# A change to a kernel

A Trainium2 kernel in Tile for eight cores. Each change is traced through the code before it is run; then its result is given, and at the end why.

## The inputs

From the reference program:

~~~python
D_MODEL = 2048
BATCH = 1
SEQ = 256
DEPTH = 1
N_MIXERS = 3
EPS = 1e-6
PLE_DIM = 256
D_FF = -(-8 * D_MODEL // (3 * 256)) * 256
SB_HEAD_DIM = 128
SB_HEADS = D_MODEL // SB_HEAD_DIM
Q_BLOCK = 128
S5_GROUP = 16
S5_GROUPS = D_MODEL // S5_GROUP
S5_STATE = 64
S5_CHUNK = 128
ML_HEADS = 8
ML_QK_DIM = D_MODEL // ML_HEADS // 2
ML_V_DIM = D_MODEL // ML_HEADS
ML_NQK = ML_HEADS * ML_QK_DIM
ML_IN = 2 * ML_NQK + 2 * D_MODEL + 2 * ML_HEADS
ML_CHUNK = 128
N_SB = (DEPTH + 2) // N_MIXERS
N_S5 = (DEPTH + 1) // N_MIXERS
N_ML = DEPTH // N_MIXERS
kernel_name = "hybrid_sb_s5_mlstm_trunk"
_drawn_inputs = setup_float32
def setup_float32(seed: int = 0) -> dict:
    key = jax.random.key(0)
    ks = iter(jax.random.split(key, 40))
    def nrm(shape, scale):
        return jax.random.normal(next(ks), shape, jnp.float32) * scale
    D = D_MODEL
    G, P, GS = S5_GROUPS, S5_STATE, S5_GROUP
    n_idx = jnp.arange(P, dtype=jnp.float32)
    f_bias = jnp.linspace(3.0, 6.0, ML_HEADS, dtype=jnp.float32)
    return {
        "x": nrm((BATCH, SEQ, D), 1.0),
        "p": nrm((DEPTH, BATCH, SEQ, PLE_DIM), 1.0),
        "norm_mix": 1.0 + nrm((DEPTH, D), 0.02),
        "norm_ffn": 1.0 + nrm((DEPTH, D), 0.02),
        "sb_w_in": nrm((N_SB, D, 3 * D), D ** -0.5),
        "sb_q_gain": 1.0 + nrm((N_SB, SB_HEAD_DIM), 0.02),
        "sb_k_gain": 1.0 + nrm((N_SB, SB_HEAD_DIM), 0.02),
        "sb_w_out": nrm((N_SB, D, D), D ** -0.5),
        "s5_w_in": nrm((N_S5, D, D), D ** -0.5),
        "s5_lam_re": -0.5 * jnp.exp(nrm((N_S5, G, P), 0.05)),
        "s5_lam_im": math.pi * n_idx + nrm((N_S5, G, P), 0.05),
        "s5_log_dt": jax.random.uniform(next(ks), (N_S5, G), jnp.float32, math.log(1e-3), math.log(1e-1)),
        "s5_b_re": nrm((N_S5, G, P, GS), (2 * GS) ** -0.5),
        "s5_b_im": nrm((N_S5, G, P, GS), (2 * GS) ** -0.5),
        "s5_c_re": nrm((N_S5, G, GS, P), (2 * P) ** -0.5),
        "s5_c_im": nrm((N_S5, G, GS, P), (2 * P) ** -0.5),
        "s5_d": nrm((N_S5, G, GS), 1.0),
        "s5_w_glu": nrm((N_S5, D, D), D ** -0.5),
        "s5_w_out": nrm((N_S5, D, D), D ** -0.5),
        "ml_w_in": nrm((N_ML, D, ML_IN), D ** -0.5),
        "ml_gate_bias": jnp.concatenate([jnp.zeros((ML_HEADS,), jnp.float32), f_bias])[None, :] + nrm((N_ML, 2 * ML_HEADS), 0.1),
        "ml_head_gain": 1.0 + nrm((N_ML, ML_HEADS, ML_V_DIM), 0.02),
        "ml_w_out": nrm((N_ML, D, D), D ** -0.5),
        "ffn_w_gate": nrm((DEPTH, D, D_FF), D ** -0.5),
        "ffn_w_up": nrm((DEPTH, D, D_FF), D ** -0.5),
        "ffn_w_down": nrm((DEPTH, D_FF, D), D_FF ** -0.5),
        "ple_norm": 1.0 + nrm((DEPTH, D), 0.02),
        "ple_w_gate": nrm((DEPTH, D, D), D ** -0.5),
        "ple_w_proj": nrm((DEPTH, PLE_DIM, D), PLE_DIM ** -0.5),
    }
def setup_float32(seed=0):
    import zlib
    import numpy as np
    out = dict(_drawn_inputs(seed))
    spreads = {}
    factors = {'norm_mix': 4.145, 'norm_ffn': 4.869, 'sb_q_gain': 8.0, 'sb_k_gain': 8.0, 'ple_norm': 8.0}
    for name, (base, spread) in spreads.items():
        noise = np.random.default_rng([zlib.crc32(name.encode()), seed]).standard_normal(out[name].shape)
        drawn = base * np.exp(spread * noise) if base else spread * noise
        out[name] = __import__('jax').numpy.asarray(drawn.astype(out[name].dtype))
    for name, factor in factors.items():
        out[name] = (out[name] * factor).astype(out[name].dtype)
    return out
def setup_inputs():
    return {k: jnp.asarray(v).astype(jnp.bfloat16) for k, v in setup_float32(0).items()}
~~~

## The kernel

This version passes the check below.

~~~python
import concourse.bass as bass
from concourse import mybir
BF = mybir.dt.bfloat16
F32 = mybir.dt.float32
ACT = mybir.ActivationFunctionType
OP = mybir.AluOpType
C8 = ("core_a", "core_b", "hbm")
P = 128
EPS = 1e-6
FF = 704
NEG = -1.0e30
def input_shard_spec():
    return {
        "norm_ffn": (None, C8),
        "ple_norm": (None, C8),
        "sb_w_out": (None, None, C8),
        "ffn_w_gate": (None, None, C8),
        "ffn_w_up": (None, None, C8),
        "ffn_w_down": (None, None, C8),
        "ple_w_gate": (None, None, C8),
        "ple_w_proj": (None, None, C8),
    }
def kernel(tc, ins, outs):
    nc = tc.nc
    with (
        tc.sbuf_pool(name="sb", bufs=1) as sb,
        tc.sbuf_pool(name="wk", bufs=2) as wk,
        tc.psum_pool(name="pt", bufs=1) as pt,
        tc.psum_pool(name="pm", bufs=7) as pm,
    ):
        build(tc, nc, ins, outs[0], sb, wk, pt, pm)
def build(tc, nc, ins, out, sb, wk, pt, pm):
    V, S, G, T, Q = nc.vector, nc.scalar, nc.gpsimd, nc.tensor, nc.sync
    ET = mybir.EngineType
    def bc(ap, n):
        return ap.unsqueeze(2).to_broadcast([ap.shape[0], ap.shape[1], n])
    x = ins["x"][0]
    xt2 = sb.tile([P, 2, 2048], BF, name="xt2", tag="w8")
    xt = [xt2[:, t, :] for t in range(2)]
    gn = sb.tile([16, P], BF, name="gn")
    gn2 = sb.tile([6, P], BF, name="gn2")
    xo = sb.tile([P, 2, 256], BF, name="xo")
    pin = sb.tile([P, 2, 256], BF, name="pin")
    for t in range(2):
        for h in range(2):
            Q.dma_start(out=xt[t][:, h * 1024 : (h + 1) * 1024], in_=x[t * P : (t + 1) * P, h * 1024 : (h + 1) * 1024])
    S.preload_act_table_set("natural_log_exp_and_others")
    S.dma_start(out=gn[:], in_=ins["norm_mix"][0].rearrange("(c p) -> c p", p=P))
    pid = Q.partition_id()
    off = pid * 256
    win = ins["sb_w_in"][0].rearrange("(c p) n -> p c n", p=P)
    wqkv = []
    for i, nm in enumerate(("wq", "wk_", "wv")):
        w = sb.tile([P, 16, 256], BF, name=nm, tag=f"w3_{i}")
        wqkv.append(w)
        for j in range(4):
            Q.dma_start(out=w[:, j * 4 : j * 4 + 4, :], in_=win[:, j * 4 : j * 4 + 4, bass.ds(off + 2048 * i, 256)])
        if i == 0:
            Q.dma_start(out=gn2[0:2, :], in_=ins["norm_ffn"][0].rearrange("(c p) -> c p", p=P))
            Q.dma_start(out=gn2[2:4, :], in_=ins["ple_norm"][0].rearrange("(c p) -> c p", p=P))
            Q.dma_start(out=gn2[4:5, :], in_=ins["sb_q_gain"][:, :])
            Q.dma_start(out=gn2[5:6, :], in_=ins["sb_k_gain"][:, :])
    Q.dma_start(out=xo[:], in_=x.rearrange("(t p) n -> p t n", p=P)[:, :, bass.ds(off, 256)])
    wo = sb.tile([P, 16, 256], BF, name="wo")
    wod = ins["sb_w_out"][0].rearrange("(c p) n -> p c n", p=P)
    for k in range(0, 16, 4):
        Q.dma_start(out=wo[:, k : k + 4], in_=wod[:, k : k + 4])
    gd = ins["ffn_w_gate"][0].rearrange("(c p) n -> p c n", p=P)
    ud = ins["ffn_w_up"][0].rearrange("(c p) n -> p c n", p=P)
    dd = ins["ffn_w_down"][0].rearrange("(r q) n -> q r n", q=FF)
    wgu0 = sb.tile([P, 2, 16, 256], BF, name="wgu0")
    wgu1 = sb.tile([P, 16, 2, 448], BF, name="wgu1")
    wpp = sb.tile([P, 2, 256], BF, name="wpp")
    HJ = [(j * P, min(P, FF - j * P)) for j in range(6)]
    wd = []
    pieces = []
    for i, src in enumerate((gd, ud)):
        for k in range(0, 16, 4):
            pieces.append((wgu0[:, i, k : k + 4], src[:, k : k + 4, 0:256]))
    for i, src in enumerate((gd, ud)):
        for k in range(0, 16, 3):
            e = min(16, k + 3)
            pieces.append((wgu1[:, k:e, i, :], src[:, k:e, 256:704]))
    pieces.append((pin[:], ins["p"][:].flatten_outer_dims().rearrange("(t p) n -> p t n", p=P)))
    pieces.append((wpp[:], ins["ple_w_proj"][0].rearrange("(c p) n -> p c n", p=P)))
    paced = []
    def late_tiles():
        for j, (o, n) in enumerate(HJ):
            if j % 2 == 0:
                w2 = sb.tile([P, 2, 8, 256], BF, name=f"wd{j}", tag=f"w3_{j // 2}")
            w = w2[:, j % 2]
            if j < 5:
                for r in range(0, 8, 4):
                    pieces.append((w[:, r : r + 4], dd[o : o + n, r : r + 4]))
            else:
                d2 = dd[o : o + n].rearrange("q (r b) n -> b q r n", b=2)
                for b in range(2):
                    pieces.append((w[b * 64 : b * 64 + 64, 0:4], d2[b]))
            wd.append(w)
        wpg = sb.tile([P, 16, 256], BF, name="wpg", tag="w8")
        src = ins["ple_w_gate"][0].rearrange("(c p) n -> p c n", p=P)
        for k in range(0, 16, 4):
            pieces.append((wpg[:, k : k + 4], src[:, k : k + 4]))
        return wpg
    def dep(d, on):
        tc.add_manual_dep(d.ins, on.ins.name, mybir.DependencyInfo(mybir.DependencyClass.Sync, mybir.DependencyReason.DATA), reason="pace")
    def load(n, gate=None):
        for i in range(n):
            o, s_ = pieces.pop(0)
            d = Q.dma_start(out=o, in_=s_)
            if gate is not None:
                dep(d, gate)
            elif len(paced) >= 4:
                dep(d, paced[-4])
            paced.append(d)
    ident = sb.tile([P, P], BF, name="ident")
    ones = sb.tile([P, P], BF, name="ones")
    ntri = sb.tile([P, P], BF, name="ntri")
    nones = sb.tile([P, P], BF, name="nones")
    msk = sb.tile([P, 2, P], BF, name="msk")
    on8 = sb.tile([8, P], F32, name="on8")
    zz = sb.tile([P, 512], BF, name="zz")
    mhalf = sb.tile([P, 1], F32, name="mhalf")
    V.memset(zz[:], 0.0)
    V.memset(ones[:], 1.0)
    V.memset(nones[:], -1.0)
    V.memset(msk[:], NEG)
    V.memset(on8[:], 1.0)
    V.memset(mhalf[:], -0.5)
    epst = sb.tile([P, 1], F32, name="epst")
    V.memset(epst[:], EPS)
    G.affine_select(out=ident[:], in_=ones[:], pattern=[[-1, P]], compare_op=OP.is_equal, fill=0.0, base=0, channel_multiplier=1)
    G.affine_select(out=ntri[:], in_=nones[:], pattern=[[-1, P]], compare_op=OP.is_gt, fill=0.0, base=0, channel_multiplier=1)
    G.affine_select(out=msk[:], in_=msk[:], pattern=[[0, 2], [-1, P]], compare_op=OP.is_ge, fill=0.0, base=0, channel_multiplier=1)
    def two(shape, dt, nm):
        return [sb.tile(shape, dt, name=f"{nm}{t}") for t in range(2)]
    mo, eo = two([P, 256], BF, "mo"), two([P, 8, 256], BF, "eo")
    m1, e1 = two([P, 256], BF, "m1"), sb.tile([P, 2, 8, 256], BF, name="e1")
    s1, es1 = two([1, P], F32, "s1"), two([8, P], F32, "es1")
    mh = [sb.tile([n, 2, P], BF, name=f"mh{i}") for i, n in enumerate((P, P, P, P, P, 64))]
    eh = [sb.tile([P, 8 if i < 5 else 9, 2, P], BF, name=f"eh{i}") for i in range(6)]
    m2, e2 = two([P, 256], BF, "m2"), two([P, 8, 256], BF, "e2")
    s2, es2 = two([P, 1], F32, "s2"), two([P, 8, 1], F32, "es2")
    mf, ef = two([P, 256], BF, "mf"), two([P, 8, 256], BF, "ef")
    allb = [b[:] for l in (eo, es1, eh, e2, es2, ef, [e1]) for b in l]
    with (
        tc.collective(replica_groups=[list(range(8))], shared_outs=allb, sems=len(allb) + 3) as cc,
        tc.manual_schedule(engines={ET.PE, ET.Activation, ET.DVE, ET.Pool, ET.SP}),
    ):
        semi = iter(cc.sems)
        def send(dst, src, pat="R p f -> S p R f"):
            s = next(semi)
            n = cc.remote_dma_broadcast_einops(dst, src, remote_sem=s, repeat=pat)
            cc.wait_inc(s, n, acquire=[dst])
        def warm(n, w=512):
            ps = pt.tile([P, 512], F32, name="warm", tag="tp")
            for i in range(n):
                T.matmul(ps[:, 0:w], zz[:, 0:P], zz[:, 0:w], start=True, stop=True)
        def bank(nm):
            return pm.tile([P, 512], F32, name=nm, tag="mm")
        warm(7)
        hT = sb.tile([P, 16, 256], BF, name="hT", tag="hT")
        em = sb.tile([P, 2], F32, name="em")
        r0 = sb.tile([P, 2], F32, name="r0")
        ssx = sb.tile([P, 2], F32, name="ssx")
        dem = sb.tile([P, 2, P], BF, name="dem")
        sqx = sb.tile([P, 2048], BF, name="sqx", tag="sqx")
        gT = sb.tile([P, 22], F32, name="gT")
        gqk = sb.tile([P, 1], F32, name="gqk")
        def gains(src, o, n):
            pg = pt.tile([P, 1024], BF, name="pg", tag="tp")
            T.transpose(pg[:, 0:n], src[:], ident[0:n, 0:n])
            V.tensor_copy(gT[:, o : o + n], pg[:, 0:n])
        def xsq(t):
            S.activation(out=sqx[:], in_=xt[t], func=ACT.Square, accum_out=ssx[:, t : t + 1])
        mx = sb.tile([P, 2], F32, name="mx")
        def xt_mm(t, hf):
            ps = pm.tile([P, 8, P], BF, name="psx", tag="mm")
            for c in range(8):
                k = hf * 8 + c
                T.transpose(ps[:, c, :], xt[t][:, k * P : (k + 1) * P], ident[:])
            return ps
        def xt_out(t, hf, ps, n):
            V.tensor_tensor(out=hT[:, hf * 8 : hf * 8 + n, t * P : (t + 1) * P], in0=ps[:, 0:n], in1=bc(gT[:, hf * 8 : hf * 8 + n], P), op=OP.mult)
            for c in range(n, 8):
                k = hf * 8 + c
                S.mul(out=hT[:, k, t * P : (t + 1) * P], in_=ps[:, c, :], mul=gT[:, k : k + 1])
        def xstat(t):
            V.tensor_scalar(out=mx[:, t : t + 1], in0=ssx[:, t : t + 1], scalar1=1.0 / 2048, scalar2=EPS, op0=OP.mult, op1=OP.add)
            V.tensor_scalar(out=em[:, t : t + 1], in0=mx[:, t : t + 1], scalar1=EPS, scalar2=None, op0=OP.mult)
            V.tensor_scalar(out=dem[:, t, :], in0=ident[:], scalar1=em[:, t : t + 1], scalar2=None, op0=OP.mult)
        def xrow(t):
            S.activation(out=r0[:, t : t + 1], in_=mx[:, t : t + 1], func=ACT.Ln)
            S.activation(out=r0[:, t : t + 1], in_=r0[:, t : t + 1], func=ACT.Exp, scale=-0.5)
        ps = xt_mm(0, 0)
        gains(gn, 0, 16)
        xt_out(0, 0, ps, 5)
        xt_out(0, 1, xt_mm(0, 1), 5)
        xsq(0)
        ps2 = [xt_mm(1, 0), xt_mm(1, 1)]
        for hf in range(2):
            xt_out(1, hf, ps2[hf], 8)
        xstat(0)
        qkT = sb.tile([P, 2, 2, 2, P], F32, name="qkT", tag="sqx")
        qT, kT = qkT[:, 0], qkT[:, 1]
        sqq = sb.tile([P, 2, 2, P], BF, name="sqq")
        sqk = sb.tile([P, 2, 2, P], BF, name="sqk")
        fq = sb.tile([P, 2, 2, P], F32, name="fq")
        fk = sb.tile([P, 2, 2, P], F32, name="fk")
        vn = [sb.tile([P, 256], BF, name=f"vn{t}") for t in range(2)]
        ISQ = float(P) ** -0.5
        pq, pk, pv, pfq, pfk = [[None, None] for i in range(5)]
        def b2(nm):
            return bank(nm)[:, 0:256].rearrange("p (h q) -> p h q", h=2)
        def projT(i, t, k0=0, k1=16):
            p_ = (pq, pk)[i]
            if k0 == 0:
                p_[t] = b2(f"pqk{i}{t}")
            for k in range(k0, k1):
                for h in range(2):
                    T.matmul(p_[t][:, h, :], wqkv[i][:, k, h * P : (h + 1) * P], hT[:, k, t * P : (t + 1) * P], start=(k == 0 and h == 0), stop=(k == 15 and h == 1))
        def sq_(i, t):
            S.activation(out=(sqq, sqk)[i][:, t], in_=(pq, pk)[i][t], func=ACT.Square, scale=ISQ)
        def fmm(i, t):
            pf = (pfq, pfk)[i]
            pf[t] = b2(f"pf{i}{t}")
            T.matmul(pf[t], ones[:], dem[:, t].unsqueeze(1).to_broadcast([P, 2, P]), start=True, stop=False)
            T.matmul(pf[t], ones[:], (sqq, sqk)[i][:, t], start=False, stop=True)
        def fact(i, t):
            f = (fq, fk)[i][:, t]
            S.activation(out=f, in_=(pfq, pfk)[i][t], func=ACT.Ln)
            S.activation(out=f, in_=f, func=ACT.Exp, scale=-0.5)
            if i == 0:
                V.scalar_tensor_tensor(out=qT[:, t], in0=pq[t], scalar=gqk[:, 0:1], in1=f, op0=OP.mult, op1=OP.mult)
            else:
                V.tensor_tensor(out=kT[:, t], in0=pk[t], in1=f, op=OP.mult)
        zu = [None] * 3
        def scores(u):
            zu[u] = bank(f"z{u}")[:, 0:256]
            if u == 0:
                for h in range(2):
                    T.matmul(zu[0][:, h * P : (h + 1) * P], kT[:, 0, h], qT[:, 0, h], start=(h == 0), stop=False)
                T.matmul(zu[0], ident[:], msk[:].rearrange("p h q -> p (h q)"), start=False, stop=True)
            else:
                h = u - 1
                for kb in range(2):
                    T.matmul(zu[u][:, kb * P : (kb + 1) * P], kT[:, kb, h], qT[:, 1, h], start=(kb == 0), stop=False)
                T.matmul(zu[u][:, P:256], ident[:], msk[:, 0, :], start=False, stop=True)
        def projv(t, k0=0, k1=16):
            if k0 == 0:
                pv[t] = bank(f"pv{t}")[:, 0:256]
            for k in range(k0, k1):
                T.matmul(pv[t], hT[:, k, t * P : (t + 1) * P], wqkv[2][:, k, :], start=(k == 0), stop=(k == 15))
        def vnorm(t):
            V.tensor_scalar(out=vn[t][:], in0=pv[t], scalar1=r0[:, t : t + 1], scalar2=None, op0=OP.mult)
        ab = [sb.tile([P, 256], F32, name=f"ab{u}") for u in range(3)]
        sp = [sb.tile([P, 256], BF, name=f"sp{u}") for u in range(3)]
        av = [sb.tile([P, 256], BF, name=f"av{u}") for u in range(3)]
        xT = [sb.tile([P, 2, P], F32, name=f"xT{t}") for t in range(2)]
        xTg = [sb.tile([P, 2, P], F32, name=f"xTg{t}") for t in range(2)]
        ppb = [sb.tile([P, 256], F32, name=f"ppb{t}") for t in range(2)]
        def own_x():
            ps = pt.tile([P, 8, P], BF, name="pxo", tag="tp")
            for t in range(2):
                for c in range(2):
                    T.transpose(ps[:, t * 2 + c, :], xo[:, t, c * P : (c + 1) * P], ident[:])
            for t in range(2):
                S.copy(out=xT[t][:], in_=ps[:, t * 2 : t * 2 + 2, :])
        def xgain(t):
            G.tensor_tensor(out=xTg[t][:], in0=xT[t][:], in1=bc(gT[:, 16:18], P), op=OP.mult)
        def abs_(u):
            S.activation(out=ab[u][:], in_=zu[u], func=ACT.Abs)
        def exp_(u):
            S.activation(out=ab[u][:], in_=ab[u][:], func=ACT.Exp, scale=-1.0)
        def ln_(u):
            S.activation(out=ab[u][:], in_=ab[u][:], func=ACT.Ln, bias=1.0)
        def sp_(u):
            V.scalar_tensor_tensor(out=sp[u][:], in0=zu[u], scalar=0.0, in1=ab[u][:], op0=OP.max, op1=OP.add)
            V.scalar_tensor_tensor(out=ab[u][:], in0=zu[u], scalar=0.0, in1=ab[u][:], op0=OP.min, op1=OP.subtract)
        def cum(u):
            cm = bank(f"cm{u}")[:, 0:256]
            if u == 0:
                T.matmul(cm, ntri[:], sp[0][:], start=True, stop=True)
            else:
                T.matmul(cm, ntri[:], sp[u][:], start=True, stop=False)
                T.matmul(cm[:, 0:P], nones[:], sp[u][:, P:256], start=False, stop=True)
            return cm
        def add_(u, cm):
            V.tensor_tensor(out=ab[u][:], in0=ab[u][:], in1=cm, op=OP.add)
            S.activation(out=av[u][:], in_=ab[u][:], func=ACT.Exp)
        def pout(t, po):
            d = V.tensor_copy(mo[t][:], po[:, 0:256])
            send(eo[t][:], mo[t][:])
            return d
        x1 = [sb.tile([P, 2, P], F32, name=f"x1{t}") for t in range(2)]
        rb = sb.tile([P, 2, P], F32, name="rb")
        pwo = [None, None]
        def wout_mm(t, c, k0=0, k1=16):
            if c == 0 and k0 == 0:
                pwo[t] = b2(f"pwo{t}")
            for k in range(k0, k1):
                T.matmul(pwo[t][:, c, :], wo[:, k, c * P : (c + 1) * P], eo[t][:, k // 2, (k % 2) * P : (k % 2 + 1) * P], start=(k == 0), stop=(k == 15))
        def wout(t):
            ps = pwo[t]
            for c in range(2):
                d = V.scalar_tensor_tensor(out=m1[t][:, c * P : (c + 1) * P], in0=ps[:, c, :], scalar=gT[:, 16 + c : 17 + c], in1=xTg[t][:, c, :], op0=OP.mult, op1=OP.add)
            send(e1[:, t], m1[t][:])
            V.tensor_tensor(out=x1[t][:], in0=ps, in1=xT[t][:], op=OP.add)
            sq = wk.tile([P, 2, P], BF, name="sq1")
            S.activation(out=sq[:], in_=x1[t][:], func=ACT.Square)
            return sq, d
        def x1sum(t, sq):
            pss = bank("pss")
            for c in range(2):
                T.matmul(pss[0:1, 0:P], ones[:, 0:1], sq[:, c, :], start=(c == 0), stop=(c == 1))
            d = V.tensor_copy(s1[t][:], pss[0:1, 0:P])
            send(es1[t][:], s1[t][:], "R p f -> S (R p) f")
            return d
        def rbc(t):
            ps = bank("prb")
            T.matmul(ps[:, 0:P], on8[:], es1[t][:], start=True, stop=True)
            S.activation(out=rb[:, t, :], in_=ps[:, 0:P], func=ACT.Ln, scale=1.0 / 2048, bias=epst[:, 0:1])
            S.activation(out=rb[:, t, :], in_=rb[:, t, :], func=ACT.Exp, scale=-0.5)
        load(1)
        projT(0, 0)
        sq_(0, 0)
        xsq(1)
        projT(1, 0, 0, 8)
        gains(gn2, 16, 6)
        V.scalar_tensor_tensor(out=gqk[:], in0=gT[:, 20:21], scalar=float(P) ** -0.5, in1=gT[:, 21:22], op0=OP.mult, op1=OP.mult)
        fmm(0, 0)
        fact(0, 0)
        projT(1, 0, 8, 16)
        sq_(1, 0)
        xrow(0)
        projT(0, 1, 0, 4)
        fmm(1, 0)
        fact(1, 0)
        xstat(1)
        projT(0, 1, 4, 16)
        sq_(0, 1)
        scores(0)
        abs_(0)
        exp_(0)
        projv(0, 0, 4)
        fmm(0, 1)
        ln_(0)
        fact(0, 1)
        sp_(0)
        projv(0, 4, 16)
        cm0 = cum(0)
        add_(0, cm0)
        vnorm(0)
        projT(1, 1, 0, 10)
        po = bank("po0")
        for h in range(2):
            T.matmul(po[:, h * P : (h + 1) * P], vn[0][:, h * P : (h + 1) * P], av[0][:, h * P : (h + 1) * P], start=True, stop=True)
        g0 = pout(0, po)
        projT(1, 1, 10, 16)
        sq_(1, 1)
        xrow(1)
        projv(1, 0, 3)
        fmm(1, 1)
        fact(1, 1)
        projv(1, 3, 14)
        own_x()
        scores(1)
        scores(2)
        abs_(1)
        exp_(1)
        projv(1, 14, 16)
        abs_(2)
        ln_(1)
        exp_(2)
        sp_(1)
        ln_(2)
        vnorm(1)
        sp_(2)
        xgain(0)
        xgain(1)
        wout_mm(0, 0, 0, 8)
        cm1 = cum(1)
        add_(1, cm1)
        wout_mm(0, 0, 8, 16)
        cm2 = cum(2)
        add_(2, cm2)
        wout_mm(0, 1)
        sqA, d0 = wout(0)
        po = bank("po1")
        for u in (1, 2):
            h = u - 1
            for kb in range(2):
                T.matmul(po[:, h * P : (h + 1) * P], vn[kb][:, h * P : (h + 1) * P], av[u][:, kb * P : (kb + 1) * P], start=(kb == 0), stop=(kb == 1))
        g1 = pout(1, po)
        load(5, g0)
        load(4, g1)
        def e1k(t, k):
            return e1[:, t, k // 2, (k % 2) * P : (k % 2 + 1) * P]
        def gu0(i, t, k0=0, k1=16, ps=None):
            if ps is None:
                ps = b2("gu0")
            for k in range(k0, k1):
                for j in range(2):
                    T.matmul(ps[:, j, :], wgu0[:, i, k, j * P : (j + 1) * P], e1k(t, k), start=(k == 0 and j == 0), stop=(k == 15 and j == 1))
            return ps
        def e1b(k):
            return e1[:, :, k // 2, (k % 2) * P : (k % 2 + 1) * P]
        def act_h(i, g, u, t=None, n=P):
            r = rb[0:n] if t is None else rb[0:n, t].unsqueeze(1).to_broadcast([n, 2, P])
            gs = wk.tile([P, 2, P], F32, name="gs")
            us = wk.tile([P, 2, P], F32, name="us")
            V.tensor_tensor(out=gs[0:n], in0=g, in1=r, op=OP.mult)
            S.activation(out=gs[0:n], in_=gs[0:n], func=ACT.Silu)
            V.tensor_tensor(out=us[0:n], in0=u, in1=r, op=OP.mult)
            V.tensor_tensor(out=mh[i][:], in0=gs[0:n], in1=us[0:n], op=OP.mult)
            if i < 5:
                send(eh[i][:], mh[i][:], "R p a f -> S p R a f")
            else:
                send(eh[5][0:64, 1:9], mh[5][:], "R p a f -> S p R a f")
                send(eh[5][64:128, 0:8], mh[5][:], "R p a f -> S p R a f")
        def pproj1():
            ps = pt.tile([P, 8, P], BF, name="pps", tag="tp")
            for t in range(2):
                for c in range(2):
                    T.transpose(ps[:, t * 2 + c, :], pin[:, t, c * P : (c + 1) * P], ident[:])
            pT = sb.tile([P, 4, P], BF, name="pT")
            S.copy(out=pT[:], in_=ps[:, 0:4, :])
            return pT
        def pproj2(pT):
            pq_ = bank("ppq")
            for t in range(2):
                for c in range(2):
                    T.matmul(pq_[:, t * 256 : t * 256 + 256], pT[:, t * 2 + c, :], wpp[:, c, :], start=(c == 0), stop=(c == 1))
            for t in range(2):
                V.tensor_scalar(out=ppb[t][:], in0=pq_[:, t * 256 : t * 256 + 256], scalar1=0.5, scalar2=None, op0=OP.mult)
        gA = gu0(0, 0)
        for c in range(2):
            wout_mm(1, c)
        sqB, d1 = wout(1)
        wpg = late_tiles()
        x1sum(0, sqA)
        uA = gu0(1, 0, 0, 8)
        d2 = x1sum(1, sqB)
        load(1, d2)
        load(len(pieces))
        uA = gu0(1, 0, 8, 16, uA)
        rbc(0)
        gB = gu0(0, 1)
        rbc(1)
        S.preload_act_table_set("silu_and_others")
        uB = gu0(1, 1)
        act_h(0, gA, uA, 0)
        act_h(1, gB, uB, 1)
        y = {j: bank(f"y{j}").rearrange("p (a t q) -> p a t q", a=2, t=2) for j in range(2, 5)}
        for k in range(16):
            for j in range(2, 5):
                T.matmul(y[j][:, 0], wgu1[:, k, 0, (j - 2) * P : (j - 1) * P], e1b(k), start=(k == 0), stop=False)
        w5 = sb.tile([P, 16, 2, 64], BF, name="w5", tag="hT")
        for j in range(2, 5):
            for k in range(16):
                T.matmul(y[j][:, 1], wgu1[:, k, 1, (j - 2) * P : (j - 1) * P], e1b(k), start=False, stop=(k == 15))
            act_h(j, y[j][:, 0], y[j][:, 1])
            if j < 4:
                S.copy(out=w5[:, :, j - 2, :], in_=wgu1[:, :, j - 2, 384:448])
        pps = pproj1()
        y5 = bank("y5")[:, 0:256].rearrange("p (t q) -> p t q", t=2)
        for k in range(16):
            T.matmul(y5, w5[:, k].rearrange("p a b -> p (a b)"), e1b(k), start=(k == 0), stop=(k == 15))
        u5 = wk.tile([64, 2, P], F32, name="u5")
        S.copy(out=u5[:], in_=y5[64:128])
        act_h(5, y5[0:64], u5[:], None, 64)
        x2 = [sb.tile([P, 2, P], F32, name=f"x2{t}") for t in range(2)]
        x2t = [sb.tile([P, 256], F32, name=f"x2t{t}") for t in range(2)]
        hr = [sb.tile([P, 1], F32, name=f"hr{t}") for t in range(2)]
        pd = [None, None]
        def hk(j, t, r):
            if j < 2:
                return eh[t][:, r, j, :]
            return eh[j][:, r, t, :]
        def down_mm(t, js):
            if pd[t] is None:
                pd[t] = pm.tile([P, 2, P], F32, name=f"pdn{t}", tag="mm")
            for j in js:
                for r in range(8 if j < 5 else 4):
                    for c in range(2):
                        h = hk(j, t, r) if j < 5 else eh[5][:, 2 * r + 1, t, :]
                        T.matmul(pd[t][:, c, :], wd[j][:, r, c * P : (c + 1) * P], h, start=(j == 0 and r == 0 and c == 0), stop=(j == 5 and r == 3 and c == 1))
        def down_out(t):
            V.tensor_tensor(out=x2[t][:], in0=pd[t][:], in1=x1[t][:], op=OP.add)
            V.tensor_tensor(out=m2[t][:].rearrange("p (c q) -> p c q", c=2), in0=x2[t][:], in1=bc(gT[:, 18:20], P), op=OP.mult)
            send(e2[t][:], m2[t][:])
            sq = wk.tile([P, 2, P], BF, name="sq2")
            S.activation(out=sq[:], in_=x2[t][:], func=ACT.Square)
            x2b = wk.tile([P, 2, P], BF, name="x2b")
            V.tensor_copy(x2b[:], x2[t][:])
            return sq, x2b
        def x2sum(t, sq, x2b):
            pss = bank("pss2")
            for c in range(2):
                T.matmul(pss[:, 0:1], sq[:, c, :], ones[:, 0:1], start=(c == 0), stop=(c == 1))
            V.tensor_copy(s2[t][:], pss[:, 0:1])
            send(es2[t][:], s2[t][:])
            px = pt.tile([P, 8, P], BF, name="px2", tag="tp")
            for c in range(2):
                T.transpose(px[:, c, :], x2b[:, c, :], ident[:])
            V.tensor_tensor(out=x2t[t][:].rearrange("p (c d) -> p c d", c=2), in0=px[:, 0:2, :], in1=ppb[t][:].rearrange("p (c d) -> p c d", c=2), op=OP.add)
        def hrow(t):
            ss = wk.tile([P, 1], F32, name="ss2")
            V.tensor_reduce(out=ss[:], in_=es2[t][:].rearrange("p r o -> p (r o)"), axis=mybir.AxisListType.X, op=OP.add)
            V.tensor_scalar(out=ss[:], in0=ss[:], scalar1=4.0 / 2048, scalar2=4.0 * EPS, op0=OP.mult, op1=OP.add)
            G.tensor_tensor(out=hr[t][:], in0=ss[:], in1=mhalf[:], op=OP.pow)
        def ple_mm(t, k0, k1, ps=None):
            if ps is None:
                ps = bank("ppl")
            for k in range(k0, k1):
                T.matmul(ps[:, 0:256], e2[t][:, k // 2, (k % 2) * P : (k % 2 + 1) * P], wpg[:, k, :], start=(k == 0), stop=(k == 15))
            return ps
        def ple_out(t, ps):
            th = wk.tile([P, 256], F32, name="th")
            S.activation(out=th[:], in_=ps[:, 0:256], func=ACT.Tanh, scale=hr[t][:, 0:1])
            V.tensor_tensor(out=th[:], in0=th[:], in1=ppb[t][:], op=OP.mult)
            V.tensor_tensor(out=mf[t][:], in0=th[:], in1=x2t[t][:], op=OP.add)
            od = out[0, t * P : (t + 1) * P, :].rearrange("p (r f) -> p r f", r=8)
            if t == 0:
                send(ef[t][:], mf[t][:])
                return [(od, ef[t][:], Q)]
            r = []
            for b in range(2):
                sl = slice(b * 64, b * 64 + 64)
                send(ef[t][sl], mf[t][sl])
                r.append((od[sl], ef[t][sl], (Q, S)[b]))
            return r
        down_mm(0, range(2))
        pproj2(pps)
        down_mm(1, range(2))
        down_mm(0, range(2, 6))
        a = down_out(0)
        down_mm(1, range(2, 4))
        x2sum(0, *a)
        hrow(0)
        down_mm(1, range(4, 6))
        b = down_out(1)
        ps0 = ple_mm(0, 0, 8)
        x2sum(1, *b)
        ps0 = ple_mm(0, 8, 16, ps0)
        o0 = ple_out(0, ps0)
        hrow(1)
        ps1 = ple_mm(1, 0, 16)
        o1 = ple_out(1, ps1)
        for i, (o, e, q) in enumerate(o0 + o1):
            d = q.dma_start(out=o, in_=e)
~~~

## The check

Each version is built for the chip and then run in the instruction-level simulator with its race detector on. The run must end, and the outputs must be finite and agree with the reference within bounds. A version can fail by a data race, a semaphore race, a deadlock, NaN or inf, wrong values, a read of memory that it has not written, or a refusal by the build. The simulator fills memory that was never written with NaN and refuses most reads of bytes that still belong to an earlier tile. Tile gives a tile its slot at its first write; tiles of one tag take their slots in the order in which the code first writes them, while other ready work may be reordered; a deadlock over slots is found when the kernel is built. The race detector takes semaphore waits and drains, with what follows from them, as order. Queue order serves between TensorE's matmuls and transposes, except in the row-tile case below; on another engine it does not order a compute instruction's write after an earlier compute instruction's read, whatever the distance. It also counts as data races, when nothing orders them, two engines on one PSUM bank and 32-partition quadrant, reads included; two matmuls from different row tiles of one tiling mode into one bank and quadrant; and two Pool instructions in which different Q7 cores both read or both write the same 16 partitions, the cores being counted from each operand's start partition. A wait on an engine's compute instruction covers its earlier compute instructions. Most reads of SBUF or PSUM bytes last written under another tensor's name are refused, padding included.

## Change 1, to the kernel above

~~~diff
--- before.py
+++ after.py
@@ -41,9 +41,10 @@
     gn2 = sb.tile([6, P], BF, name="gn2")
     xo = sb.tile([P, 2, 256], BF, name="xo")
     pin = sb.tile([P, 2, 256], BF, name="pin")
-    for t in range(2):
+    def xload(t):
         for h in range(2):
             Q.dma_start(out=xt[t][:, h * 1024 : (h + 1) * 1024], in_=x[t * P : (t + 1) * P, h * 1024 : (h + 1) * 1024])
+    xload(0)
     S.preload_act_table_set("natural_log_exp_and_others")
     S.dma_start(out=gn[:], in_=ins["norm_mix"][0].rearrange("(c p) -> c p", p=P))
     pid = Q.partition_id()
@@ -55,6 +56,8 @@
         wqkv.append(w)
         for j in range(4):
             Q.dma_start(out=w[:, j * 4 : j * 4 + 4, :], in_=win[:, j * 4 : j * 4 + 4, bass.ds(off + 2048 * i, 256)])
+        if i == 1:
+            xload(1)
         if i == 0:
             Q.dma_start(out=gn2[0:2, :], in_=ins["norm_ffn"][0].rearrange("(c p) -> c p", p=P))
             Q.dma_start(out=gn2[2:4, :], in_=ins["ple_norm"][0].rearrange("(c p) -> c p", p=P))
@@ -197,9 +200,6 @@
         xt_out(0, 0, ps, 5)
         xt_out(0, 1, xt_mm(0, 1), 5)
         xsq(0)
-        ps2 = [xt_mm(1, 0), xt_mm(1, 1)]
-        for hf in range(2):
-            xt_out(1, hf, ps2[hf], 8)
         xstat(0)
         qkT = sb.tile([P, 2, 2, 2, P], F32, name="qkT", tag="sqx")
         qT, kT = qkT[:, 0], qkT[:, 1]
@@ -257,7 +257,7 @@
         sp = [sb.tile([P, 256], BF, name=f"sp{u}") for u in range(3)]
         av = [sb.tile([P, 256], BF, name=f"av{u}") for u in range(3)]
         xT = [sb.tile([P, 2, P], F32, name=f"xT{t}") for t in range(2)]
-        xTg = [sb.tile([P, 2, P], F32, name=f"xTg{t}") for t in range(2)]
+        xTg = [sb.tile([P, 2, P], F32, name=f"xTg{t}", tag=f"xTg{t}") for t in range(2)]
         ppb = [sb.tile([P, 256], F32, name=f"ppb{t}") for t in range(2)]
         def own_x():
             ps = pt.tile([P, 8, P], BF, name="pxo", tag="tp")
@@ -321,71 +321,75 @@
             T.matmul(ps[:, 0:P], on8[:], es1[t][:], start=True, stop=True)
             S.activation(out=rb[:, t, :], in_=ps[:, 0:P], func=ACT.Ln, scale=1.0 / 2048, bias=epst[:, 0:1])
             S.activation(out=rb[:, t, :], in_=rb[:, t, :], func=ACT.Exp, scale=-0.5)
-        load(1)
         projT(0, 0)
         sq_(0, 0)
-        xsq(1)
-        projT(1, 0, 0, 8)
+        xrow(0)
+        projT(1, 0, 0, 6)
         gains(gn2, 16, 6)
         V.scalar_tensor_tensor(out=gqk[:], in0=gT[:, 20:21], scalar=float(P) ** -0.5, in1=gT[:, 21:22], op0=OP.mult, op1=OP.mult)
         fmm(0, 0)
         fact(0, 0)
-        projT(1, 0, 8, 16)
+        projT(1, 0, 6, 16)
         sq_(1, 0)
-        xrow(0)
-        projT(0, 1, 0, 4)
+        warm(1)
         fmm(1, 0)
         fact(1, 0)
-        xstat(1)
-        projT(0, 1, 4, 16)
-        sq_(0, 1)
+        ps2 = [xt_mm(1, 0), xt_mm(1, 1)]
+        for hf in range(2):
+            xt_out(1, hf, ps2[hf], 8)
+        projv(0, 0, 4)
         scores(0)
         abs_(0)
         exp_(0)
-        projv(0, 0, 4)
-        fmm(0, 1)
         ln_(0)
-        fact(0, 1)
         sp_(0)
-        projv(0, 4, 16)
+        projv(0, 4, 14)
         cm0 = cum(0)
+        projv(0, 14, 16)
         add_(0, cm0)
         vnorm(0)
-        projT(1, 1, 0, 10)
+        xsq(1)
+        xstat(1)
+        projT(0, 1, 0, 4)
         po = bank("po0")
         for h in range(2):
             T.matmul(po[:, h * P : (h + 1) * P], vn[0][:, h * P : (h + 1) * P], av[0][:, h * P : (h + 1) * P], start=True, stop=True)
         g0 = pout(0, po)
-        projT(1, 1, 10, 16)
+        projT(0, 1, 4, 16)
+        sq_(0, 1)
+        xrow(1)
+        projT(1, 1, 0, 4)
+        fmm(0, 1)
+        fact(0, 1)
+        projT(1, 1, 4, 16)
         sq_(1, 1)
-        xrow(1)
-        projv(1, 0, 3)
+        own_x()
+        xgain(0)
+        xgain(1)
+        wout_mm(0, 0, 0, 6)
         fmm(1, 1)
         fact(1, 1)
-        projv(1, 3, 14)
-        own_x()
+        wout_mm(0, 0, 6, 16)
+        wout_mm(0, 1)
+        sqA, d0 = wout(0)
         scores(1)
         scores(2)
         abs_(1)
         exp_(1)
-        projv(1, 14, 16)
         abs_(2)
         ln_(1)
+        sp_(1)
         exp_(2)
-        sp_(1)
         ln_(2)
+        projv(1, 0, 8)
+        cm1 = cum(1)
+        sp_(2)
+        add_(1, cm1)
+        projv(1, 8, 16)
+        cm2 = cum(2)
         vnorm(1)
-        sp_(2)
-        xgain(0)
-        xgain(1)
-        wout_mm(0, 0, 0, 8)
-        cm1 = cum(1)
-        add_(1, cm1)
-        wout_mm(0, 0, 8, 16)
-        cm2 = cum(2)
         add_(2, cm2)
-        wout_mm(0, 1)
-        sqA, d0 = wout(0)
+        x1sum(0, sqA)
         po = bank("po1")
         for u in (1, 2):
             h = u - 1
@@ -393,6 +397,7 @@
                 T.matmul(po[:, h * P : (h + 1) * P], vn[kb][:, h * P : (h + 1) * P], av[u][:, kb * P : (kb + 1) * P], start=(kb == 0), stop=(kb == 1))
         g1 = pout(1, po)
         load(5, g0)
+        load(4, d0)
         load(4, g1)
         def e1k(t, k):
             return e1[:, t, k // 2, (k % 2) * P : (k % 2 + 1) * P]
@@ -434,27 +439,28 @@
             for t in range(2):
                 V.tensor_scalar(out=ppb[t][:], in0=pq_[:, t * 256 : t * 256 + 256], scalar1=0.5, scalar2=None, op0=OP.mult)
         gA = gu0(0, 0)
+        uA = gu0(1, 0)
+        y = {j: bank(f"y{j}").rearrange("p (a t q) -> p a t q", a=2, t=2) for j in range(2, 5)}
+        def gate1(t):
+            for k in range(16):
+                for j in range(2, 5):
+                    T.matmul(y[j][:, 0, t], wgu1[:, k, 0, (j - 2) * P : (j - 1) * P], e1k(t, k), start=(k == 0 and t == 0), stop=False)
         for c in range(2):
             wout_mm(1, c)
         sqB, d1 = wout(1)
         wpg = late_tiles()
-        x1sum(0, sqA)
-        uA = gu0(1, 0, 0, 8)
+        gate1(0)
         d2 = x1sum(1, sqB)
         load(1, d2)
         load(len(pieces))
-        uA = gu0(1, 0, 8, 16, uA)
+        gB = gu0(0, 1)
         rbc(0)
-        gB = gu0(0, 1)
         rbc(1)
         S.preload_act_table_set("silu_and_others")
+        act_h(0, gA, uA, 0)
         uB = gu0(1, 1)
-        act_h(0, gA, uA, 0)
         act_h(1, gB, uB, 1)
-        y = {j: bank(f"y{j}").rearrange("p (a t q) -> p a t q", a=2, t=2) for j in range(2, 5)}
-        for k in range(16):
-            for j in range(2, 5):
-                T.matmul(y[j][:, 0], wgu1[:, k, 0, (j - 2) * P : (j - 1) * P], e1b(k), start=(k == 0), stop=False)
+        gate1(1)
         w5 = sb.tile([P, 16, 2, 64], BF, name="w5", tag="hT")
         for j in range(2, 5):
             for k in range(16):
@@ -470,6 +476,9 @@
         S.copy(out=u5[:], in_=y5[64:128])
         act_h(5, y5[0:64], u5[:], None, 64)
         x2 = [sb.tile([P, 2, P], F32, name=f"x2{t}") for t in range(2)]
+        x1g = [sb.tile([P, 2, P], F32, name=f"x1g{t}", tag=f"xTg{t}") for t in range(2)]
+        for t in range(2):
+            G.tensor_tensor(out=x1g[t][:], in0=x1[t][:], in1=bc(gT[:, 18:20], P), op=OP.mult)
         x2t = [sb.tile([P, 256], F32, name=f"x2t{t}") for t in range(2)]
         hr = [sb.tile([P, 1], F32, name=f"hr{t}") for t in range(2)]
         pd = [None, None]
@@ -486,9 +495,10 @@
                         h = hk(j, t, r) if j < 5 else eh[5][:, 2 * r + 1, t, :]
                         T.matmul(pd[t][:, c, :], wd[j][:, r, c * P : (c + 1) * P], h, start=(j == 0 and r == 0 and c == 0), stop=(j == 5 and r == 3 and c == 1))
         def down_out(t):
+            for c in range(2):
+                V.scalar_tensor_tensor(out=m2[t][:, c * P : (c + 1) * P], in0=pd[t][:, c, :], scalar=gT[:, 18 + c : 19 + c], in1=x1g[t][:, c, :], op0=OP.mult, op1=OP.add)
+            send(e2[t][:], m2[t][:])
             V.tensor_tensor(out=x2[t][:], in0=pd[t][:], in1=x1[t][:], op=OP.add)
-            V.tensor_tensor(out=m2[t][:].rearrange("p (c q) -> p c q", c=2), in0=x2[t][:], in1=bc(gT[:, 18:20], P), op=OP.mult)
-            send(e2[t][:], m2[t][:])
             sq = wk.tile([P, 2, P], BF, name="sq2")
             S.activation(out=sq[:], in_=x2[t][:], func=ACT.Square)
             x2b = wk.tile([P, 2, P], BF, name="x2b")
@@ -519,17 +529,17 @@
             th = wk.tile([P, 256], F32, name="th")
             S.activation(out=th[:], in_=ps[:, 0:256], func=ACT.Tanh, scale=hr[t][:, 0:1])
             V.tensor_tensor(out=th[:], in0=th[:], in1=ppb[t][:], op=OP.mult)
-            V.tensor_tensor(out=mf[t][:], in0=th[:], in1=x2t[t][:], op=OP.add)
+            last = V.tensor_tensor(out=mf[t][:], in0=th[:], in1=x2t[t][:], op=OP.add)
             od = out[0, t * P : (t + 1) * P, :].rearrange("p (r f) -> p r f", r=8)
             if t == 0:
                 send(ef[t][:], mf[t][:])
-                return [(od, ef[t][:], Q)]
+                return [(od, ef[t][:], Q)], last
             r = []
             for b in range(2):
                 sl = slice(b * 64, b * 64 + 64)
                 send(ef[t][sl], mf[t][sl])
                 r.append((od[sl], ef[t][sl], (Q, S)[b]))
-            return r
+            return r, last
         down_mm(0, range(2))
         pproj2(pps)
         down_mm(1, range(2))
@@ -543,9 +553,11 @@
         ps0 = ple_mm(0, 0, 8)
         x2sum(1, *b)
         ps0 = ple_mm(0, 8, 16, ps0)
-        o0 = ple_out(0, ps0)
+        o0, _ = ple_out(0, ps0)
         hrow(1)
         ps1 = ple_mm(1, 0, 16)
-        o1 = ple_out(1, ps1)
+        o1, last = ple_out(1, ps1)
         for i, (o, e, q) in enumerate(o0 + o1):
             d = q.dma_start(out=o, in_=e)
+            if i == 0:
+                dep(d, last)
~~~

### Trace

1. The hunks, in order.
- Input loads: `xload(0)` stays first. `xload(1)` moves behind the wk weights on the SP queue and still writes `xt[1]` (tag `w8`).
- Prologue: the transposes of token block 1, `xt_mm(1, ...)` and `xt_out(1, ...)`, leave the prologue.
- `xTg{t}` gets its own explicit tag.
- Attention order: `load(1)` is removed. `xrow(0)` moves up, `warm(1)` is added (tag `tp`), and `xsq(1)` and `xstat(1)` move behind `vnorm(0)`. The projections of block 1, `own_x`, `xgain`, `wout_mm(0, ...)`, `wout(0)`, the scores and `x1sum(0, ...)` are reordered.
- Loads: `load(4, d0)` is added between `load(5, g0)` and `load(4, g1)`.
- FFN: `uA` is computed in one piece. `gate1(t)` writes `y[j][:, 0, t]` per token block, with `gate1(0)` before `d2`. `act_h(0)` moves before `uB`.
- `x1g{t}` is added on tag `xTg{t}`, written on Pool.
- `down_out`: `m2` is formed directly from `pd` and `x1g`.
- `ple_out` also returns `last`, and the first output DMA depends on it.

2. `xload(1)`. `xt2` is written by DMAs into two distinct halves of dim 1. Its block-1 readers are `xt_mm(1, ...)` and `xsq(1)`, both later in the code. `wpg` shares tag `w8` and is first written by pieces loaded after `d2`, past both readers. Those loads wait for the release of `xt2`, and nothing that `xt2` still needs waits on them. This closes.

3. Removal of `xt_out(1, ...)` from the prologue. `hT[:, k, 128:256]` is read first by `projT(0, 1, 0, 4)`, which now follows `xt_out(1, hf, ps2[hf], 8)`. `projv(0, ...)` reads only columns 0:128. The writers precede the readers.

4. `xrow(0)` reads `mx[:, 0:1]`, written by `xstat(0)` in the prologue. `r0[:, 0:1]` is read at `vnorm(0)`, later. This closes.

5. The move of `xsq(1)`. `xsq` is `S.activation(out=sqx[:], in_=xt[t], func=ACT.Square, accum_out=...)`. `sqx` is `[P, 2048]` BF, 4096 bytes a partition, on `tag="sqx"`. `qkT` is `[P, 2, 2, 2, P]` F32, also 4096 bytes, on `tag="sqx"`. Pool `sb` has `bufs=1`, so the two share one slot. Is `sqx` finished when `qkT` is first written?
- Old order: `xsq(0)`, then `xsq(1)`, then `fact(0, 0)`, whose `V.scalar_tensor_tensor(out=qT[:, 0], ...)` is the first write to `qkT`. Every access of `sqx` came before it.
- New order: `xsq(0)`, `projT(0, 0)`, ..., `fact(0, 0)`, `fact(1, 0)`, `scores(0)`, `abs_(0)`, `exp_(0)`, `ln_(0)`, `sp_(0)`, `cum(0)`, `add_(0, cm0)`, `vnorm(0)`, and only then `xsq(1)`.
The slot goes to `qkT` only when every accessor of `sqx` is done, and `xsq(1)` is one of them. The tile() call for `qkT` already stood before `xsq(1)` in the old text, so the first write is what decides.

6. Can `xsq(1)` run ahead to free the slot? The block runs under `tc.manual_schedule(engines={ET.PE, ET.Activation, ET.DVE, ET.Pool, ET.SP})`, which names all five engines, so ACT keeps the code order. Before `xsq(1)` on ACT stands `abs_(0)`, which reads `zu[0]`. `zu[0]` is written by `scores(0)`, whose matmuls read `kT[:, 0, h]` and `qT[:, 0, h]`. Those come from `fact(0, 0)` and `fact(1, 0)` on DVE. The cycle is: the DVE write of `qT[:, 0]` waits for the release of `sqx`; the release waits for `xsq(1)`; `xsq(1)` stands behind `abs_(0)` on ACT; `abs_(0)` waits for `scores(0)`; `scores(0)` waits for that DVE write. The Trainium skill's page on PSUM says that the ScalarE and VectorE queues are strict FIFO, but what keeps `xsq(1)` behind `abs_(0)` here is the fixed schedule. Even if ACT could reorder, `exp_`, `ln_` and the square have no way past a fixed schedule. The cycle holds on every schedule of this code, and slot deadlocks are found when the kernel is built.

7. Loads against `gate1(0)`. Pieces 0 to 7 are `wgu0`. For i = 0, `range(0, 16, 3)` gives k = 0, 3, 6, 9, 12, 15, six pieces with indices 8 to 13. With `load(1)` gone, the loads before `gate1(0)` are 5 + 4 + 4 = 13, indices 0 to 12, so k reaches 14. Piece 13, `wgu1[:, 15:16, 0, :]`, is issued by `load(1, d2)`, and `d2 = x1sum(1, sqB)` is written after `gate1(0)`. Does anything else write row k = 15? Nothing does. At k = 15 `gate1(0)` multiplies by `wgu1[:, 15, 0, ...]`, which is unwritten in code order. The later DMA would only be ordered after that read. This is a second fault, a read of unwritten memory, but it appears only when the kernel runs.

8. `uA` in one piece reads `wgu0[:, 1, ...]`, indices 4 to 7, all loaded within the 13. This is clean.

9. The `mm` slots, seven of them. Held across the FFN start: gA, uA, y2, y3, y4, five. `pwo1` makes six, and `pss` for `x1sum(1)`, first written after the last read of `pwo1`, makes six again. `gB` takes a bank freed by an earlier evacuation. `prb` takes another and is freed by its Ln. `act_h(0)` frees gA and uA before `uB`. No cycle shows here.

10. `gate1` flags. `start` is set only at k = 0, t = 0, and it clears the whole bank's bits on the quadrants written. Columns for t = 1 and a = 1 then find clear bits and overwrite on their first matmul, as the Trainium skill's PSUM page describes. The values are right apart from step 7.

11. `x1g` on tag `xTg{t}`. `xTg[t]` is last read in `wout(t)` on DVE, before `x1g` is written. The Pool operands `x1`, `gT` and `x1g` are all in SBUF, legal for GpSimd. In `down_out`, `m2 = pd * g + x1 * g` equals the old product, with one PSUM input. `dep(d, last)` points to an earlier instruction. These close.

12. Weighing. Two faults stand. The `sqx`/`qkT` slot cycle of steps 5 and 6 is certain on every schedule and is met when the kernel is built. The unwritten `wgu1` row of step 7 would show only in a run that is not reached. The forecast is a deadlock over the `sqx` slot.

Verdict before the run: it deadlocks (chance of passing: 2 in 100).

### Result

The version deadlocked.

~~~text
concourse.bass_interp.DeadlockException: Deadlock detected!
Tile qkT_256 (needed by I-339, InstTensorScalarPtr from kernel.py::234) is waiting for a slot of tag 'sqx' of pool 'sb' (bufs=1); all of that tag's slots are held by sqx_219.
If the tiles on a line above must be live at the same time, raise bufs= for their tag or give some of them another tag.
Core 0, ins I-368, InstTensorTensor from kernel.py::236 deadlocked waiting for instruction I-339, InstTensorScalarPtr from kernel.py::234 to start in instruction I-368
Core 0, ins I-387, InstTensorTensor from kernel.py::187 deadlocked waiting for instruction I-368, InstTensorTensor from kernel.py::236 to start in instruction I-387
Core 0, ins I-388, InstTensorTensor from kernel.py::187 deadlocked waiting for instruction I-387, InstTensorTensor from kernel.py::187 to start in instruction I-388
Core 0, ins I-395, InstMatmult from kernel.py::242 deadlocked waiting for instruction I-368, InstTensorTensor from kernel.py::236 to complete in instruction I-395
Core 0, ins I-395, InstMatmult from kernel.py::242 deadlocked waiting for instruction I-339, InstTensorScalarPtr from kernel.py::234 to complete in instruction I-395
Core 0, ins I-396, InstMatmult from kernel.py::242 deadlocked waiting for instruction I-368, InstTensorTensor from kernel.py::236 to complete in instruction I-396
Core 0, ins I-396, InstMatmult from kernel.py::242 deadlocked waiting for instruction I-339, InstTensorScalarPtr from kernel.py::234 to complete in instruction I-396
Core 0, ins I-396, InstMatmult from kernel.py::242 deadlocked waiting for instruction I-395, InstMatmult from kernel.py::242 to start in instruction I-396
Core 0, ins I-397, InstMatmult from kernel.py::243 deadlocked waiting for instruction I-396, InstMatmult from kernel.py::242 to start in instruction I-397
Core 0, ins I-397, InstMatmult from kernel.py::243 deadlocked waiting for instructio
~~~

## Trying a fix

Steps 5 and 6 found it: `qkT_256`, needed by I-339, waits for the `sqx` slot that `sqx_219` holds until the moved `xsq(1)`. The square needs another destination; its own block of `xt2` is dead by then. Step 7's missing piece 13 is mended too.

~~~diff
--- before.py
+++ after.py
@@ -168,5 +168,4 @@
         ssx = sb.tile([P, 2], F32, name="ssx")
         dem = sb.tile([P, 2, P], BF, name="dem")
-        sqx = sb.tile([P, 2048], BF, name="sqx", tag="sqx")
         gT = sb.tile([P, 22], F32, name="gT")
         gqk = sb.tile([P, 1], F32, name="gqk")
@@ -176,5 +175,5 @@
             V.tensor_copy(gT[:, o : o + n], pg[:, 0:n])
         def xsq(t):
-            S.activation(out=sqx[:], in_=xt[t], func=ACT.Square, accum_out=ssx[:, t : t + 1])
+            S.activation(out=xt[t], in_=xt[t], func=ACT.Square, accum_out=ssx[:, t : t + 1])
         mx = sb.tile([P, 2], F32, name="mx")
         def xt_mm(t, hf):
@@ -399,5 +398,5 @@
         load(5, g0)
         load(4, d0)
-        load(4, g1)
+        load(5, g1)
         def e1k(t, k):
             return e1[:, t, k // 2, (k % 2) * P : (k % 2 + 1) * P]
~~~

`qkT` now has tag `sqx` alone. Each in-place square follows the last transposes of its block, and `wpg` takes `w8` only after both squares. SBUF does not grow, which matters because about 2 KiB seems free. Fourteen loads cover indices 0 to 13, so `gate1(0)` finds row 15 written. The `mm` count peaks at seven at `prb`, exactly the limit. The remaining risk is a race in the reordered part that the deadlock hid. Chance of passing: 87 in 100.

The patched version passed the check.

The run confirms that the patched version builds and passes the check; it was not run on a chip. The patch cures the fault and keeps the moved `xsq(1)`. It gives up the contents of `xt[t]` after each square, which nothing reads later, and piece 13 now waits for `g1` instead of `d2`. The hunk `load(5, g1)` was not tested alone. The try's figure for free SBUF is too high: the printed tiles, counted against the roughly 208 KiB a partition that is usable, leave nearer 1 KiB than 2 KiB. The patch needs none of it. Another place to mend step 7 is `gate1(0)` itself, with its last row left until after `load(1, d2)`.

## Why change 1 failed

A slot passes to the next tile of its tag only when every access of the earlier tile is done, and the fixed order of five engines lets nothing move ahead to free it. Before the change `xsq(1)` stood ahead of `fact(0, 0)`. For step 7 the rule is that a read must follow in the code the load that fills its bytes; before the change the whole gate product on `wgu1` stood after `load(len(pieces))`.

On a chip. The build stops while the instructions are being ordered, so no program exists and nothing reaches a chip.

The trace in hindsight. The forecast was right, by the real cause. Steps 5 and 6 decided it. The failing build does not settle steps 7 to 11.

Step 7's count holds: 13 pieces, indices 0 to 12, and the sixth gate piece, k = 15, comes with `load(1, d2)`. The fault stands in the code but was never reached in a run. The patched version lacks it, since `load(5, g1)` brings that piece before `gate1(0)`.

The failing build did not settle step 2's release order or step 9's bank count either. The patched version keeps the `w8` tiles and the order in which the `mm` tiles are first written, so its run bears out that neither makes a cycle.

To carry over. When a read or a write of a tile is moved later, find every tile that shares its tag and slot, and check that the last access of the earlier tile does not depend, through the fixed engine order, on the first write of the later one.
